# A change to a kernel

A Trainium2 kernel in Tile. Each change is traced through the code before it is run; then its result is given, and at the end why.

## The inputs

From the reference program:

~~~python
D_MODEL = 2048
BATCH = 1
SEQ = 512
DEPTH = 1
CHUNK = 64
D_MIX = D_MODEL
D_REC = D_MIX // 2
REC_BLOCKS = 8
REC_BLOCK_W = D_REC // REC_BLOCKS
CONV_W = 4
LRU_C = 8.0
D_ATT = D_MIX - D_REC
HEAD_DIM = 128
N_HEADS = D_ATT // HEAD_DIM
Q_BLOCK = 128
D_FF = -(-8 * D_MODEL // (3 * 256)) * 256
D_IN = 2 * D_REC + 3 * D_ATT + N_HEADS
EPS = 1e-6
kernel_name = "hymba_rglru_fox_adaln_block"
_drawn_inputs = setup_inputs
def setup_inputs(seed: int = 0) -> dict:
    key = jax.random.key(seed)
    ks = jax.random.split(key, 24)
    f32 = jnp.float32
    nrm = lambda k, shape, s: jax.random.normal(k, shape, f32) * s
    a0 = jax.random.uniform(ks[10], (DEPTH, D_REC), f32, 0.9, 0.999)
    return {
        'x': jax.random.normal(ks[0], (BATCH, SEQ, D_MODEL), f32),
        'c': jax.random.normal(ks[1], (BATCH, D_MODEL), f32),
        'w_ada': nrm(ks[2], (DEPTH, D_MODEL, 6 * D_MODEL), 0.5 * D_MODEL ** -0.5),
        'b_ada': nrm(ks[3], (DEPTH, 6 * D_MODEL), 0.02),
        'g_mix': 1.0 + nrm(ks[4], (DEPTH, D_MODEL), 0.02),
        'w_in': nrm(ks[5], (DEPTH, D_MODEL, D_IN), D_MODEL ** -0.5),
        'conv_w': nrm(ks[6], (DEPTH, CONV_W, D_REC), CONV_W ** -0.5),
        'conv_b': nrm(ks[7], (DEPTH, D_REC), 0.02),
        'w_gate_a': nrm(ks[8], (DEPTH, REC_BLOCKS, REC_BLOCK_W, REC_BLOCK_W), REC_BLOCK_W ** -0.5),
        'b_gate_a': nrm(ks[9], (DEPTH, D_REC), 0.02),
        'w_gate_x': nrm(ks[11], (DEPTH, REC_BLOCKS, REC_BLOCK_W, REC_BLOCK_W), REC_BLOCK_W ** -0.5),
        'b_gate_x': nrm(ks[12], (DEPTH, D_REC), 0.02),
        'lru_logit': jnp.log(a0) - jnp.log1p(-a0),
        'b_forget': 2.0 + nrm(ks[13], (DEPTH, N_HEADS), 0.5),
        'g_q': 1.0 + nrm(ks[14], (DEPTH, HEAD_DIM), 0.02),
        'g_k': 1.0 + nrm(ks[15], (DEPTH, HEAD_DIM), 0.02),
        'g_out_rec': 1.0 + nrm(ks[16], (DEPTH, D_REC), 0.02),
        'g_out_att': 1.0 + nrm(ks[17], (DEPTH, D_ATT), 0.02),
        'w_out': nrm(ks[18], (DEPTH, D_MIX, D_MODEL), D_MIX ** -0.5),
        'g_ffn': 1.0 + nrm(ks[19], (DEPTH, D_MODEL), 0.02),
        'w_up': nrm(ks[20], (DEPTH, D_MODEL, 2 * D_FF), D_MODEL ** -0.5),
        'w_down': nrm(ks[21], (DEPTH, D_FF, D_MODEL), D_FF ** -0.5),
    }
def setup_inputs(seed=0):
    import zlib
    import numpy as np
    out = dict(_drawn_inputs(seed))
    spreads = {}
    factors = {'g_mix': 8.0,
     'conv_b': 5.128,
     'b_gate_a': 25.655,
     'b_gate_x': 24.035,
     'g_q': 8.0,
     'g_k': 8.0,
     'g_out_rec': 25.243,
     'g_out_att': 24.831,
     'g_ffn': 8.0}
    for name, (base, spread) in spreads.items():
        noise = np.random.default_rng([zlib.crc32(name.encode()), seed]).standard_normal(out[name].shape)
        drawn = base * np.exp(spread * noise) if base else spread * noise
        out[name] = __import__('jax').numpy.asarray(drawn.astype(out[name].dtype))
    for name, factor in factors.items():
        out[name] = (out[name] * factor).astype(out[name].dtype)
    return out
~~~

## The kernel

This version passes the check below. Parts that the changes do not touch are left out, as marked.

~~~python
from contextlib import ExitStack
import concourse.bass as bass
import concourse.tile as tile
from concourse import mybir
from concourse.masks import make_identity
from concourse._compat import with_exitstack
F32 = mybir.dt.float32
F32R = mybir.dt.float32r
AF = mybir.ActivationFunctionType
ALU = mybir.AluOpType
AX = mybir.AxisListType
P = 128
D = 2048
S = 512
KT = D // P
NT = S // P
D_REC = 1024
NB = 8
NH = 8
DFF = 5632
FT = DFF // P
EPS = 1e-6
LRU_C = 8.0
GELU_C = 0.044715
GELU_S = 0.7978845608028654
HEAD_DIM = 128
NEG = -1.0e30
SH1, SC1, GT1, SH2, SC2, GT2 = range(6)
V_BADA, V_GMIX, V_GFFN = 0, 96, 112
V_CW, V_CB, V_BA, V_BX, V_LAM, V_GREC, V_GATT, V_GQ, V_GK = 128, 160, 168, 176, 184, 192, 200, 208, 209
NVEC = 210
AHEAD = 2000
RAW = 2
EVAC = 2500
MIX_STEPS = (12, 13, 14, 15)
FORGET_STEP = 4
MIXREC_STEPS = (1, 4)
R1STEP = (7, 9)
T_STEPS = ((10, 11, 13, 15), (0, 4, 9, 15))
YR0_AHEAD = 80
CARRY = (0, 0, 1, 1, 1, 3, 6)
WO_ADA = 5
H_ADA = (3, 4, 7, 10, 14)
HS_STEPS = (6, 7, 8, 9)
ADA_LATE = -300
SPILL_LATE = -900
PARTS = [24, 20]
HS = S // 2
NP = KT // 2
STD = 2
def R(ap):
    return ap.bitcast(F32R)
@with_exitstack
def block_kernel(ctx, tc, xT, crow, adaT, vecs, bfr, w1, wyr, wqkv0, wqkv, wgate, wout, wup0, wups, wdown, outT):
    nc = tc.nc
    PSUM = bass.MemoryType.PSUM
    cp = ctx.enter_context(tc.tile_pool(name="cp", bufs=1))
    wp = ctx.enter_context(tc.tile_pool(name="wp", bufs=3))
    ap_ = ctx.enter_context(tc.tile_pool(name="ap", bufs=2))
    pgp = ctx.enter_context(tc.tile_pool(name="pgp", bufs=1))
    sp = ctx.enter_context(tc.tile_pool(name="sp", bufs=4))
    psa = ctx.enter_context(tc.tile_pool(name="psa", bufs=4, space=PSUM))
    psm = ctx.enter_context(tc.tile_pool(name="psm", bufs=4, space=PSUM))
    drp = ctx.enter_context(tc.tile_pool(name="drp", bufs=1, space=bass.MemoryType.DRAM))
    TAGS = {"h": 32, "b": 16, "c": 16, "d": 4}
    def page(name, tag, shape=None):
        return pgp.tile(shape or [P, S], F32, tag=tag, name=name, bufs=TAGS[tag])
    def acc(name):
        return psa.tile([P, S], F32, tag="acc", name=name)
    def misc(name):
        return psm.tile([P, S], F32, tag="misc", name=name, bufs=3)
    def rgp(name):
        return psm.tile([P, S], F32, tag="rg", name=name, bufs=1)
    def small(w, name, bufs=4):
        return sp.tile([P, w], F32, tag=f"s{w}_{bufs}", name=name, bufs=bufs)
    c_b = cp.tile([P, D], F32, name="c_b")
    vec = cp.tile([P, NVEC], F32, name="vec")
    with tc.high_priority(offset=100000):
        cr = wp.tile([P, 2048], F32, tag="raw", name="cr", bufs=RAW)
        nc.sync.dma_start(out=cr[:1, 1024:2048], in_=crow[:, 1024:2048])
        nc.sync.dma_start(out=c_b[:, :1024], in_=crow[:, :1024].broadcast_to([P, 1024]))
        one = cp.tile([P, P], F32, name="ones")
        nc.vector.memset(one, 1.0)
        nc.scalar.activation(c_b[:, :1024], c_b[:, :1024], AF.Silu)
        for q in (2, 3):
            cs = slice(q * 512, (q + 1) * 512)
            pc = acc(f"cps{q}")
            nc.tensor.matmul(pc, lhsT=one[:1, :], rhs=cr[:1, cs], start=True, stop=True)
            nc.scalar.activation(c_b[:, cs], pc, AF.Silu)
        nc.sync.dma_start(out=vec, in_=vecs)
    ident = cp.tile([P, P], F32, name="ident")
    make_identity(nc, ident)
    ones = one
    mhalf = cp.tile([P, 8], F32, name="mhalf")
    nc.gpsimd.memset(mhalf, -0.5)
    dmask = cp.tile([P, P], F32, name="dmask")
# ... lines 97 to 99 left out
    ident_r = cp.tile([P, P], F32, name="ident_r")
    dmask_r = cp.tile([P, P], F32, name="dmask_r")
    nc.scalar.activation(R(ident_r), ident, AF.Copy)
    nc.scalar.activation(R(dmask_r), dmask, AF.Copy)
    triu = cp.tile([P, P], F32, name="triu")
    nc.gpsimd.affine_select(out=triu, in_=ones, pattern=[[1, P]], compare_op=ALU.is_ge,
                            fill=0.0, base=0, channel_multiplier=-1)
    bfb = cp.tile([P, NH], F32, name="bfb")
    nc.sync.dma_start(out=bfb, in_=bfr.broadcast_to([P, NH]))
    def vcol(base, i=0):
        return vec[:, base + i:base + i + 1]
    ada_acc = [cp.tile([P, 2, KT], F32, name=f"ada_acc{j}") for j in range(6)]
    mods = [cp.tile([P, KT], F32, name=f"mod{j}") for j in range(6)]
    def ada_block(j, i):
        for hf in range(2):
            t = ap_.tile([P, 1024], F32, tag="ada", name=f"ada{j}_{i}_{hf}")
            nc.sync.dma_start(out=t, in_=adaT[j * KT + i, :, hf * 1024:(hf + 1) * 1024])
            cs = c_b[:, hf * 1024:(hf + 1) * 1024]
            ac = ada_acc[j][:, hf, i:i + 1]
            nc.vector.scalar_tensor_tensor(out=t, in0=t, scalar=1.0, in1=cs, op0=ALU.mult, op1=ALU.mult, accum_out=ac)
    def ada_fast(j, i):
        for hf in range(2):
            cs = slice(hf * 1024, (hf + 1) * 1024)
            if hf:
                t = pgp.tile([P, 1024], F32, tag="qk", name=f"adf{j}_{i}", bufs=2)
            else:
                t = ap_.tile([P, 1024], F32, tag="ada", name=f"ada{j}_{i}")
            nc.sync.dma_start(out=t, in_=adaT[j * KT + i, :, cs])
            nc.vector.scalar_tensor_tensor(out=t, in0=t, scalar=1.0, in1=c_b[:, cs],
                                           op0=ALU.mult, op1=ALU.mult, accum_out=ada_acc[j][:, hf, i:i + 1])
    def ada_fin(j):
        nc.vector.tensor_add(mods[j], ada_acc[j][:, 0, :], ada_acc[j][:, 1, :])
        nc.vector.tensor_add(mods[j], mods[j], vec[:, V_BADA + j * KT:V_BADA + (j + 1) * KT])
    pending = []
    tail_lo = []
    def ada_some(n):
        with tc.high_priority(offset=ADA_LATE), tc.issue_after(tail_lo[-1]):
            for _ in range(n):
                if pending:
                    pending.pop(0)()
    def queue_ada(j, fin=None):
        for i in range(KT):
            pending.append(lambda j=j, i=i: ada_block(j, i))
        last = pending.pop()
        def tail():
            last()
            ada_fin(j)
            if fin:
                fin()
        pending.append(tail)
    def split_to(src, name, tag):
        hi, lo = page(name + "h", tag), page(name + "l", tag)
        nc.scalar.activation(R(hi), src, AF.Copy)
        nc.vector.tensor_sub(R(lo), src, hi)
        return hi, lo
    def wsplit(raw_ap, n, name):
        hi = wp.tile([P, 1024], F32, tag="whi", name=name + "h")
        lo = wp.tile([P, 1024], F32, tag="wlo", name=name + "l")
        nc.scalar.activation(R(hi[:, :n]), raw_ap, AF.Copy)
        tail_lo.append(nc.vector.tensor_sub(R(lo[:, :n]), raw_ap, hi[:, :n]).ins)
        return hi, lo
    def mm(ps, l, r, start, stop):
        nc.tensor.matmul(ps, lhsT=R(l), rhs=R(r), start=start, stop=stop)
    def stream(src, kts, width, name, raw_hook=None, ahead=AHEAD):
        for q in range(len(kts) // 4):
            with tc.high_priority(offset=ahead):
                raw = wp.tile([P, 2048], F32, tag="raw", name=f"{name}r{q}", bufs=RAW)
                nc.sync.dma_start(out=raw[:, :4 * width], in_=src[kts[q * 4] // 4])
            if raw_hook:
                raw_hook(q, raw)
            for hf in range(2):
                with tc.high_priority(offset=ahead):
                    hi, lo = wsplit(raw[:, hf * 2 * width:(hf + 1) * 2 * width], 2 * width, f"{name}{q}_{hf}")
                for k2 in range(2):
                    yield kts[q * 4 + hf * 2 + k2], hi[:, k2 * width:(k2 + 1) * width], lo[:, k2 * width:(k2 + 1) * width]
    def fm_group(src, kts, act, name, width=512, ps=None, hooks=None, **kw):
        nf = width // P
        if ps is None:
            ps = [acc(f"{name}p{f}") for f in range(nf)]
        for n, (kt, hi, lo) in enumerate(stream(src, kts, width, name, **kw)):
            ah, al = act[kt]
            for f in range(nf):
                fs = slice(f * P, (f + 1) * P)
                st, en = n == 0, n == len(kts) - 1
                mm(ps[f], hi[:, fs], ah, st, False)
                mm(ps[f], hi[:, fs], al, False, False)
                mm(ps[f], lo[:, fs], ah, False, en)
            for fn in hooks.get(n, ()) if hooks else ():
                fn()
        return ps
    def tm_group(src, act, name, width, hooks=None, **kw):
        ps = [acc(f"{name}p{t}") for t in range(NT)]
        for n, (kt, hi, lo) in enumerate(stream(src, list(range(KT)), width, name, **kw)):
            ah, al = act[kt]
            for t in range(NT):
                ts = slice(t * P, (t + 1) * P)
                st, en = n == 0, n == KT - 1
                mm(ps[t][:, :width], ah[:, ts], hi, st, False)
                mm(ps[t][:, :width], ah[:, ts], lo, False, False)
                mm(ps[t][:, :width], al[:, ts], hi, False, en)
            for fn in hooks.get(n, ()) if hooks else ():
                fn()
        return ps
    def rms_rstd(ssum, out, n, inv=None):
        nc.gpsimd.tensor_scalar(out=out, in0=ssum, scalar1=1.0 / n, scalar2=EPS, op0=ALU.mult, op1=ALU.add)
        if inv is not None:
            nc.gpsimd.tensor_copy(out=inv, in_=out)
        nc.gpsimd.tensor_tensor(out, out, mhalf[:, :out.shape[-1]], ALU.pow)
        if inv is not None:
            nc.gpsimd.tensor_mul(inv, inv, out)
    def rstd_parts(ssq, n, name, inv=None, times=None, bank=None):
        tok = small(NT, name + "t")
        bank = bank or rgp
        def sums():
            ps = bank(name + "a")
            for t in range(NT):
                nc.tensor.matmul(ps[:, t:t + 1], lhsT=ssq[:, t * P:(t + 1) * P], rhs=ones[:, 0:1], start=True, stop=True)
            nc.vector.tensor_copy(out=tok, in_=ps[:, :NT])
            rms_rstd(tok, tok, n, inv)
            if times is not None:
                nc.gpsimd.tensor_mul(tok, tok, times)
        def spread():
            pb = bank(name + "b")
            for t in range(NT):
                nc.tensor.matmul(pb[:, t * P:(t + 1) * P], lhsT=tok[:, t:t + 1].broadcast_to([P, P]), rhs=ident,
                                 start=True, stop=True)
            out = cp.tile([P, S], F32, name=name, tag="rstd_b", bufs=2)
            nc.scalar.activation(out, pb, AF.Copy)
            return out
        return sums, spread
    def rstd_bcast(*a, **kw):
        sums, spread = rstd_parts(*a, **kw)
        sums()
        return spread()
    def square_acc(ssq, src, first, name, tag):
        if first:
            nc.scalar.activation(ssq, src, AF.Square)
        else:
            sq = page(name, tag)
            nc.scalar.activation(sq, src, AF.Square)
            nc.vector.tensor_add(ssq, ssq, sq)
    def log1p_exp(dst, z, w, name):
        e = small(w, name + "e", 2)
        s = small(w, name + "s", 2)
        q = small(w, name + "q", 2)
        nc.scalar.activation(e, z, AF.Abs)
        nc.scalar.activation(e, e, AF.Exp, scale=-1.0)
        nc.vector.tensor_scalar_add(s, e, 2.0)
        nc.vector.reciprocal(s, s)
        nc.vector.tensor_mul(s, s, e)
        nc.vector.tensor_mul(q, s, s)
        nc.vector.tensor_scalar(out=dst, in0=q, scalar1=2.0 / 15.0, scalar2=2.0 / 13.0, op0=ALU.mult, op1=ALU.add)
        for k in (11, 9, 7, 5, 3, 1):
            nc.vector.tensor_mul(dst, dst, q)
            nc.vector.tensor_scalar_add(dst, dst, 2.0 / k)
        nc.vector.tensor_mul(dst, dst, s)
    ssq_x = cp.tile([P, S], F32, name="ssq_x", tag="ssq", bufs=2)
    bg = cp.tile([P, KT], F32, name="bg")
    nc.vector.tensor_scalar_add(bg, vec[:, V_BADA + SC1 * KT:V_BADA + (SC1 + 1) * KT], 1.0)
    def load_x(kt, name):
        t = ap_.tile([P, S], F32, tag="x", name=f"{name}{kt}", bufs=2)
        nc.sync.dma_start(out=t, in_=xT[kt])
        return t
    A = []
# ... lines 264 to 266 left out
    def w1_loads(kt):
        ada_fast(SC1, kt)
        xt = page(f"x{kt}", "b")
        nc.sync.dma_start(out=xt, in_=xT[kt])
        xs.append(xt)
        raws = [page(f"w1r{kt}_{i}", "d") for i in range(2)]
        for i in range(2):
            nc.sync.dma_start(out=raws[i], in_=w1[kt][:, i * 512:(i + 1) * 512])
        return xt, raws
    for kt in range(KT):
# ... lines 277 to 281 left out
        a = cp.tile([P, 1], F32, name=f"A{kt}")
        nc.vector.scalar_tensor_tensor(out=a, in0=ada_acc[SC1][:, 0, kt:kt + 1], scalar=ada_acc[SC1][:, 1, kt:kt + 1],
                                       in1=bg[:, kt:kt + 1], op0=ALU.add, op1=ALU.add)
        nc.vector.tensor_mul(a, a, vcol(V_GMIX, kt))
        A.append(a)
        h, l = page(f"hph{kt}", "h"), page(f"hpl{kt}", "h")
        nc.scalar.activation(R(h), xt, AF.Copy, scale=a)
        nc.vector.scalar_tensor_tensor(out=R(l), in0=xt, scalar=a, in1=h, op0=ALU.mult, op1=ALU.subtract)
        hp.append((h, l))
        wh = wp.tile([P, 1024], F32, tag="whi", name=f"w1h{kt}")
        wl = wp.tile([P, 1024], F32, tag="wlo", name=f"w1l{kt}")
# ... lines 293 to 297 left out
        for f in range(8):
            fs = slice(f * P, (f + 1) * P)
            mm(w1ps[f], wh[:, fs], h, kt == 0, False)
            mm(w1ps[f], wh[:, fs], l, False, False)
            mm(w1ps[f], wl[:, fs], h, False, kt == KT - 1)
    xr = [None] * 8
    for f in (4, 5, 6, 7, 0, 1, 2, 3):
        t = page(f"xr{f}", "c")
        if f % 2:
            nc.vector.tensor_copy(out=t, in_=w1ps[f])
        else:
            nc.scalar.activation(t, w1ps[f], AF.Copy)
        xd = drp.tile([P, S], F32, name=f"xrd{f}")
        with tc.high_priority(offset=SPILL_LATE):
            nc.sync.dma_start(out=xd, in_=t)
        xr[f] = xd
    rstd_x = rstd_bcast(ssq_x, D, "rstd_x", bank=acc)
    hs_ = []
    sh1 = []
    def make_h(kt):
        s1 = cp.tile([P, 1], F32, name=f"sh1_{kt}")
        nc.vector.scalar_tensor_tensor(out=s1, in0=ada_acc[SH1][:, 0, kt:kt + 1], scalar=ada_acc[SH1][:, 1, kt:kt + 1],
                                       in1=vcol(V_BADA + SH1 * KT, kt), op0=ALU.add, op1=ALU.add)
        sh1.append(s1)
        t = xs[kt]
        nc.vector.scalar_tensor_tensor(out=t, in0=t, scalar=A[kt], in1=rstd_x, op0=ALU.mult, op1=ALU.mult)
        h, l = page(f"hh{kt}", "h"), page(f"hl{kt}", "h")
        nc.scalar.activation(R(h), t, AF.Identity, bias=s1)
        nc.vector.scalar_tensor_tensor(out=R(l), in0=t, scalar=s1, in1=h, op0=ALU.add, op1=ALU.subtract)
        hs_.append((h, l))
    def sh1_block(kt):
        ada_fast(SH1, kt)
        make_h(kt)
    hk0 = {}
    for kt in range(10):
        hk0.setdefault(kt * 8 // 5, []).append(lambda kt=kt: sh1_block(kt))
    yr0 = fm_group(wyr[0], list(range(KT)), hp, "yr0", hooks=hk0, ahead=YR0_AHEAD,
                   ps=[misc(f"yr0p{f}") for f in range(3)] + [rgp("yr0p3")])
    yr = []
    for f in range(4):
        t = page(f"yr{f}", "c")
        nc.vector.tensor_mul(t, yr0[f], rstd_x)
        yd = drp.tile([P, S], F32, name=f"yrd{f}")
        with tc.high_priority(offset=SPILL_LATE):
            nc.sync.dma_start(out=yd, in_=t)
        yr.append(yd)
    queue_ada(GT1)
    queue_ada(SC2)
    queue_ada(SH2)
    queue_ada(GT2)
    def add(hooks, n, *fns):
        hooks.setdefault(n, []).extend(fns)
        return hooks
    def ada1():
        ada_some(1)
    cum = cp.tile([P, NT, NH], F32, name="cum")
    cum_d = drp.tile([NT * NH, P], F32, name="cum_d")
    y_att = [None] * NH
    ssq_att = None
    def forget(ps):
        z = cp.tile([P, NT * NH], F32, name="z")
        z3 = z.rearrange("p (t h) -> p t h", t=NT)
        for t in range(NT):
            nc.vector.tensor_add(z3[:, t, :], ps[t][:, 384:392], bfb)
        def rest():
            lf = cp.tile([P, NT * NH], F32, name="lf")
            log1p_exp(lf, z, NT * NH, "lf")
            nc.vector.scalar_tensor_tensor(out=lf, in0=z, scalar=0.0, in1=lf, op0=ALU.min, op1=ALU.subtract)
            pc = rgp("pc")
            nc.tensor.matmul(pc[:, 0:32], lhsT=triu, rhs=lf, start=True, stop=True)
            nc.tensor.matmul(pc[:, 32:64], lhsT=ones, rhs=lf, start=True, stop=True)
            tot = cp.tile([P, 2, 32], F32, name="tot")
            nc.vector.tensor_copy(out=tot.rearrange("p a b -> p (a b)"), in_=pc[:, 0:64])
            cumf = cum.rearrange("p t h -> p (t h)")
            nc.vector.tensor_copy(out=cumf[:, 0:8], in_=tot[:, 0, 0:8])
            run = tot[:, 1, 0:8]
            for t in range(1, NT):
                nc.vector.tensor_add(cumf[:, t * 8:(t + 1) * 8], tot[:, 0, t * 8:(t + 1) * 8], run)
                if t < NT - 1:
                    nc.vector.tensor_add(tot[:, 1, t * 8:(t + 1) * 8], tot[:, 1, t * 8:(t + 1) * 8], run)
                    run = tot[:, 1, t * 8:(t + 1) * 8]
            pt = rgp("pt")
            nc.tensor.transpose(out=pt[:32, :P], in_=cumf, identity=ident)
            ct = cp.tile([P, P], F32, name="ct")
            nc.vector.tensor_copy(out=ct[:32, :], in_=pt[:32, :P])
            nc.sync.dma_start(out=cum_d, in_=ct[:32, :])
        return rest
    cum_v = cum_d.rearrange("(t h) p -> h t p", h=NH)
    gqs = cp.tile([P, 1], F32, name="gqs")
    nc.vector.tensor_scalar_mul(gqs, vcol(V_GQ), HEAD_DIM ** -0.5)
    def head_evac(h, ps):
        qk = pgp.tile([P, NT, 2 * P], F32, tag="qk", name=f"qk{h}", bufs=2)
        v = page(f"v{h}", "d", [P, NT, P])
        for t in range(NT):
            if t % 2:
                nc.vector.tensor_copy(out=qk[:, t, :], in_=ps[t][:, 0:256])
            else:
                nc.scalar.activation(qk[:, t, :], ps[t][:, 0:256], AF.Copy)
            nc.scalar.activation(v[:, t, :], ps[t][:, 256:384], AF.Copy)
        return qk[:, :, 0:P], qk[:, :, P:2 * P], v
    def attention(h, q, k, v):
        st = {}
        def stats():
            ss = small(8, f"ss{h}")
            for a, z in ((0, q), (1, k)):
                sq = page(f"sq{h}_{a}", "b", [P, NT, P])
                nc.scalar.activation(sq, z, AF.Square)
                nc.vector.tensor_reduce(out=ss[:, 4 * a:4 * a + 4], in_=sq, axis=AX.X, op=ALU.add)
            rms_rstd(ss, ss, HEAD_DIM)
            for a, z in ((0, q), (1, k)):
                nc.vector.tensor_tensor(z, z, ss[:, 4 * a:4 * a + 4].unsqueeze(2).broadcast_to([P, NT, P]), ALU.mult)
        def qk_t():
            qkT = []
            for a, z, g in ((0, q, gqs), (1, k, vcol(V_GK))):
# ... lines 412 to 415 left out
                nc.scalar.activation(zt, pt, AF.Copy, scale=g)
                qkT.append(zt)
            st["qk"] = qkT
            cb = ap_.tile([P, NT, P], F32, tag="cb", name=f"cb{h}", bufs=1)
# ... lines 420 to 422 left out
            for b in range(NT):
                n = (b + 1) * P
                bt = page(f"bt{h}_{b}", "b")
                nc.scalar.activation(bt[:, :n], cbf[:, :n], AF.Identity, scale=-1.0, bias=cum[:, b, h:h + 1])
                st["p"].append(bt)
        def score(b):
            qT, kT = st["qk"]
            n = (b + 1) * P
            bs = slice(b * P, n)
            ps = misc(f"s{h}_{b}")
            nc.tensor.matmul(ps[:, :n], lhsT=qT[:, bs], rhs=kT[:, :n], start=True, stop=False)
            mm(ps[:, bs], ident_r, dmask_r, False, True)
            p = st["p"][b]
            nm, sm = small(1, f"nm{h}_{b}"), small(1, f"sm{h}_{b}")
# ... lines 437 to 441 left out
        def pt_(kb):
            pt = misc(f"pt{h}_{kb}")
            ks = slice(kb * P, (kb + 1) * P)
            for b in range(kb, NT):
                nc.tensor.transpose(out=pt[:, b * P:(b + 1) * P], in_=st["p"][b][:, ks], identity=ident)
            qs = slice(kb * P, S)
            pT = page(f"pT{h}_{kb}", "b")
            nc.scalar.activation(pT[:, qs], pt[:, qs], AF.Copy)
            st[kb] = pT
        def pv(kb):
# ... lines 452 to 456 left out
            if kb == NT - 1:
                if h == NH - 1:
                    y = pgp.tile([P, 1024], F32, tag="qk", name=f"ya{h}", bufs=2)[:, :S]
# ... lines 460 to 465 left out
                else:
                    y_att[h] = drp.tile([P, S], F32, name=f"yad{h}")
                    nc.sync.dma_start(out=y_att[h], in_=y)
        L = lambda f, *a: (lambda: f(*a))
        return [L(stats), L(qk_t), L(score, 0), L(score, 1), L(score, 2), L(score, 3),
                L(pt_, 0), L(pt_, 1), L(pv, 0), L(pt_, 2), L(pv, 1), L(pt_, 3), L(pv, 2), L(pv, 3)]
    spn = cp.tile([P, NB], F32, name="spn")
    zl = cp.tile([P, NB], F32, name="zl")
    hs = [None] * NB
    def gelu2(y, name, tag):
        w = page(name, tag)
        nc.scalar.activation(w, y, AF.Square)
        nc.vector.scalar_tensor_tensor(out=w, in0=w, scalar=1.0 / GELU_C, in1=y, op0=ALU.add, op1=ALU.mult)
        nc.scalar.activation(w, w, AF.Tanh, scale=GELU_C * GELU_S)
        nc.vector.scalar_tensor_tensor(out=w, in0=w, scalar=1.0, in1=y, op0=ALU.add, op1=ALU.mult)
        return w
    nc.vector.tensor_scalar_mul(zl, vec[:, V_LAM:V_LAM + NB], -1.0)
    def make_spn():
        log1p_exp(spn, zl, NB, "spn")
        nc.vector.scalar_tensor_tensor(out=spn, in0=zl, scalar=0.0, in1=spn, op0=ALU.max, op1=ALU.add)
        nc.vector.tensor_scalar_mul(spn, spn, -LRU_C)
    bin_ = cp.tile([P, 12], F32, name="bin")
    ba = []
    def bias_in(kt):
        if kt == 0:
            ba.extend(page(f"ba{j}", "c") for j in range(3))
        for j, sd in enumerate((w1[kt][:, :512], w1[kt][:, 512:],
                                wyr[0][kt // 4][:, (kt % 4) * 512:(kt % 4 + 1) * 512])):
            src = ap_.tile([P, S], F32, tag="x", name=f"bw{kt}_{j}", bufs=2)
            nc.sync.dma_start(out=src, in_=sd)
            s1 = sh1[kt]
            if kt == 0:
                nc.vector.tensor_scalar_mul(ba[j], src, s1)
            else:
                nc.vector.scalar_tensor_tensor(out=ba[j], in0=src, scalar=s1, in1=ba[j], op0=ALU.mult, op1=ALU.add)
    def bias_sum():
        ps = rgp("binp")
        for f in range(12):
            nc.tensor.matmul(ps[:, f:f + 1], lhsT=ba[f // 4][:, (f % 4) * P:(f % 4 + 1) * P], rhs=ones[:, 0:1],
                             start=True, stop=True)
        nc.vector.tensor_copy(out=bin_, in_=ps[:, :12])
    def rec_pair(ns):
        X, U, GP, RG, IG, last = {}, {}, {}, {}, {}, {}
        PG = []
        def conv(n):
            x = page(f"xrl{n}", "c")
            nc.sync.dma_start(out=x, in_=xr[n])
            X[n] = x
            nc.vector.tensor_mul(x, x, rstd_x)
            nc.scalar.activation(x, x, AF.Identity, bias=bin_[:, n:n + 1])
            u = page(f"u{n}", "c")
            nc.scalar.activation(u, x, AF.Identity, scale=vcol(V_CW, n * 4 + 3), bias=vcol(V_CB, n))
            for j in (1, 2, 3):
                nc.vector.scalar_tensor_tensor(out=u[:, j:], in0=x[:, :S - j], scalar=vcol(V_CW, n * 4 + 3 - j),
                                               in1=u[:, j:], op0=ALU.mult, op1=ALU.add)
            U[n] = u
            gw = page(f"gw{n}", "c", [P, 256])
            nc.sync.dma_start(out=gw, in_=wgate[n])
            GP[n] = gw
        def gate(n, a):
            ps = rgp(f"gp{n}_{a}") if len(PG) == 3 else misc(f"gp{n}_{a}")
            cs = slice(a * P, (a + 1) * P)
            nc.tensor.matmul(ps, lhsT=GP[n][:, cs], rhs=U[n], start=True, stop=True)
            PG.append(ps)
        def gates():
            for n in ns:
                for a in range(2):
                    g = page(f"g{n}_{a}", "c")
                    last["sig"] = nc.scalar.activation(g, PG.pop(0), AF.Sigmoid, bias=vcol(V_BA + a * NB, n))
                    (RG, IG)[a][n] = g
            with tc.issue_after(last["sig"].ins):
                for n in ns:
                    nc.scalar.activation(X[n], RG[n], AF.Tanh, scale=spn[:, n:n + 1])
                for n in ns:
                    last["exp"] = nc.scalar.activation(RG[n], RG[n], AF.Exp, scale=spn[:, n:n + 1])
            for n in ns:
                nc.vector.tensor_mul(IG[n], IG[n], U[n])
            for n in ns:
                nc.vector.tensor_mul(U[n], RG[n], RG[n])
                nc.vector.scalar_tensor_tensor(out=X[n], in0=U[n], scalar=1.0, in1=X[n], op0=ALU.add, op1=ALU.mult)
        def scan():
            with tc.issue_after(last["exp"].ins):
                for n in ns:
                    nc.scalar.activation(X[n], X[n], AF.Sqrt, scale=-1.0)
            for n in ns:
                nc.vector.tensor_mul(IG[n], IG[n], X[n])
            for n in ns:
                nc.vector.tensor_tensor_scan(out=U[n], data0=RG[n], data1=IG[n], initial=0.0, op0=ALU.mult, op1=ALU.add)
                hs[n] = U[n]
        def finish():
            for n in ns:
                if n < 4:
                    yl = page(f"yrl{n}", "c")
                    nc.sync.dma_start(out=yl, in_=yr[n])
                    nc.scalar.activation(yl, yl, AF.Identity, bias=bin_[:, 8 + n:9 + n])
                    rec_out(n, gelu2(yl, f"ge{n}", "c"))
                else:
                    hs[n] = drp.tile([P, S], F32, name=f"hsd{n}")
                    nc.sync.dma_start(out=hs[n], in_=U[n])
        L = lambda f, *a: (lambda: f(*a))
        n0, n1 = ns
        return [L(conv, n0), L(conv, n1), L(gate, n0, 0), L(gate, n0, 1), L(gate, n1, 0), L(gate, n1, 1), L(gates), L(scan), L(finish)]
    ssq_att = cp.tile([P, S], F32, name="ssq_att", tag="ssq", bufs=2)
    ssq_rec = cp.tile([P, S], F32, name="ssq_rec", tag="ssq", bufs=2)
    def rec_out(n, g):
        y = hs[n]
        nc.vector.scalar_tensor_tensor(out=y, in0=g, scalar=0.5, in1=y, op0=ALU.mult, op1=ALU.mult)
        square_acc(ssq_rec, y, n == 0, f"sqr{n}", "c")
        if n < 4:
            hs[n] = drp.tile([P, S], F32, name=f"yrecd{n}")
            nc.sync.dma_start(out=hs[n], in_=y)
        else:
            hs[n] = y
    ATT_STEPS = (None, 6, 8, 8, 9, 9, 12, 12, 13, 13, 14, 14, 15, 15)
    LAST_STEPS = (None, 3, 5, 5, 6, 6, 9, 9, 10, 10, 13, 13, 13, 13)
    REC_STEPS = (4, 8)
    carry = []
    hk0 = {}
    for i in range(6):
        add(hk0, i * 2, lambda i=i: sh1_block(10 + i))
    ps = tm_group(wqkv0, hs_, "h0", 392, hooks=hk0)
    frest = None
    for h in range(NH):
        with tc.high_priority(offset=EVAC):
            ev = head_evac(h, ps)
        if h == 0:
            frest = forget(ps)
            make_spn()
        att = attention(h, *ev)
        att[0]()
        hk = {}
        for n, f in zip(CARRY, carry):
            add(hk, n, f)
        carry = []
        if h == 0:
            add(hk, FORGET_STEP, frest)
        for n, f in zip((ATT_STEPS if h < NH - 1 else LAST_STEPS)[1:], att[1:]):
            add(hk, n, f)
        if h < 2:
            for kt in range(8):
                add(hk, kt * 2, lambda kt=kt + 8 * h: bias_in(kt))
        if h == 2:
            add(hk, 1, bias_sum)
        if 2 <= h < 6:
            rp = rec_pair((2 * h - 4, 2 * h - 3))
            for n, f in zip(REC_STEPS, rp):
                add(hk, n, f)
            carry = rp[len(REC_STEPS):]
        if h >= 2:
            for n in H_ADA:
                add(hk, n, ada1)
        if h < NH - 1:
            ps = tm_group(wqkv[h], hs_, f"h{h + 1}", 384, hooks=hk)
    add(hk, 8, ada1)
    att_rms = cp.tile([P, NT], F32, name="att_rms")
    mix = [None] * KT
    def reload(src, name):
        t = ap_.tile([P, S], F32, tag="x", name=name, bufs=2)
        nc.sync.dma_start(out=t, in_=src)
        return t
    def mix_att(i):
        y = reload(y_att[i], f"yal{i}") if i < NH - 1 else y_att[i]
        h, l = page(f"mx{8 + i}h", "b"), page(f"mx{8 + i}l", "b")
        g = vcol(V_GATT, i)
        nc.scalar.activation(R(h), y, AF.Copy, scale=g)
        nc.vector.scalar_tensor_tensor(out=R(l), in0=y, scalar=g, in1=h, op0=ALU.mult, op1=ALU.subtract)
        mix[8 + i] = (h, l)
    def load_hs(n):
        t = page(f"hsl{n}", "c")
        nc.sync.dma_start(out=t, in_=hs[n])
        hs[n] = t
    for i in range(4):
        add(hk, HS_STEPS[i], lambda i=i: load_hs(4 + i))
        add(hk, MIX_STEPS[i], lambda i=i: mix_att(i))
    yr1 = fm_group(wyr[1], list(range(KT)), hs_, "yr1", hooks=hk)
    for i in range(4, NH):
        mix_att(i)
    gy = []
    for f in range(4):
# ... lines 645 to 649 left out
        nc.vector.scalar_tensor_tensor(out=w, in0=w, scalar=1.0, in1=g, op0=ALU.add, op1=ALU.mult)
        gy.append(w)
    for f in range(4):
        rec_out(4 + f, gy[f])
# ... lines 654 to 656 left out
    def mix_sums():
        att_sums()
        rec_sums()
    def mix_rec():
        st_att.append(att_spread())
        ratio = rec_spread()
        for i in range(NB):
            y = reload(hs[i], f"hsr{i}") if i < 4 else hs[i]
            nc.vector.scalar_tensor_tensor(out=y, in0=y, scalar=vcol(V_GREC, i), in1=ratio, op0=ALU.mult, op1=ALU.mult)
            mix[i] = split_to(y, f"mx{i}", "h")
    def bank(i, f, name):
        return acc(name) if i % 2 == 0 else (misc(name) if f < 3 else rgp(name))
    korder = list(range(8, 16)) + list(range(8))
    a2 = cp.tile([P, KT], F32, name="a2")
    hr = []
    a2_done = []
    def with_a2():
        if not a2_done:
            while len(pending) > KT:
                ada_some(1)
            nc.vector.scalar_tensor_tensor(out=a2, in0=mods[SC2], scalar=1.0, in1=vec[:, V_GFFN:V_GFFN + KT], op0=ALU.add, op1=ALU.mult)
            a2_done.append(1)
    def make_hr(kt):
        h, l = page(f"hrh{kt}", "h"), page(f"hrl{kt}", "h")
        s = a2[:, kt:kt + 1]
        nc.scalar.activation(R(h), x1[kt], AF.Copy, scale=s)
        nc.vector.scalar_tensor_tensor(out=R(l), in0=x1[kt], scalar=s, in1=h, op0=ALU.mult, op1=ALU.subtract)
        hr.append((h, l))
    ssq_1 = cp.tile([P, S], F32, name="ssq_1", tag="ssq", bufs=2)
    x1 = [None] * KT
    late = []
    def x1_fin(t, kt):
        xt = load_x(kt, "x3_")
        nc.vector.scalar_tensor_tensor(out=t, in0=t, scalar=mods[GT1][:, kt:kt + 1], in1=xt, op0=ALU.mult, op1=ALU.add)
        square_acc(ssq_1, t, kt == 0, f"sq1_{kt}", "d")
    for g in range(4):
        hk = {}
        for n in range(WO_ADA):
            add(hk, 16 * n // WO_ADA, ada1)
        if g == 0:
            add(hk, MIXREC_STEPS[0], mix_sums)
            add(hk, MIXREC_STEPS[1], mix_rec)
        for n, fn in zip((5, 7, 9, 11), late):
            add(hk, n, fn)
        late = []
        ps = fm_group(wout[g], korder, mix, f"wo{g}", hooks=hk, ps=[bank(g, f, f"wo{g}p{f}") for f in range(4)])
        for f in range(4):
            kt = g * 4 + f
# ... lines 705 to 713 left out
            if g < 3:
                late.append(lambda t=t, kt=kt: x1_fin(t, kt))
            else:
                square_acc(ssq_1, t, kt == 0, f"sq1_{kt}", "d")
            if g == 3:
                with_a2()
            if g == 3 and f == 0:
                for k2 in range(12):
                    make_hr(k2)
            if g == 3:
                make_hr(kt)
    r1 = []
    x1d = [None] * KT
    T = {p: [None] * NP for p in range(1, 8)}
    b11 = []
    t_tags = ["b"] * 14 + ["h"] * 28 + ["h"] * 4 + ["b"] * 2 + ["c"] * 8
    def make_h2(kt):
        t = ap_.tile([P, S], F32, tag="x", name=f"h2x{kt}", bufs=2)
        nc.vector.scalar_tensor_tensor(out=t, in0=x1[kt], scalar=a2[:, kt:kt + 1], in1=r1[0], op0=ALU.mult, op1=ALU.mult)
        nc.scalar.activation(t, t, AF.Identity, bias=mods[SH2][:, kt:kt + 1])
        x1d[kt] = drp.tile([P, S], F32, name=f"x1d{kt}")
        nc.sync.dma_start(out=x1d[kt], in_=x1[kt])
        return t
    def t_split(src, name):
        hi, lo = page(name + "h", t_tags.pop(0)), page(name + "l", t_tags.pop(0))
        nc.scalar.activation(R(hi), src, AF.Copy)
        nc.vector.tensor_sub(R(lo), src, hi)
        return hi, lo
    def make_t(j):
# ... lines 743 to 748 left out
        if j % 2 == 0:
            b11[:] = [page(f"tb{j}h", t_tags.pop(0)), page(f"tb{j}l", t_tags.pop(0))]
        cs = slice((j % 2) * HS, (j % 2 + 1) * HS)
        hi, lo = b11[0][:, cs], b11[1][:, cs]
# ... lines 753 to 755 left out
        for (pa, pb), src, nm in (((2, 3), t2, "tc"), ((5, 6), ta, "td"), ((7, 4), tb, "te")):
# ... lines 757 to 759 left out
    def up_bias(q, raw, acc_):
        for k in range(4):
            kt = q * 4 + k
            src = raw[:, k * 512:(k + 1) * 512]
            s2 = mods[SH2][:, kt:kt + 1]
            if kt == 0:
                nc.vector.tensor_scalar_mul(acc_, src, s2)
            else:
                nc.vector.scalar_tensor_tensor(out=acc_, in0=src, scalar=s2, in1=acc_, op0=ALU.mult, op1=ALU.add)
    actd = []
    def spill_act(src, f):
        hi, lo = page(f"ach{f}", "c"), page(f"acl{f}", "c")
        nc.scalar.activation(R(hi), src, AF.Copy)
        nc.vector.tensor_sub(R(lo), src, hi)
        d = drp.tile([2, P, S], F32, name=f"actd{f}")
        nc.sync.dma_start(out=d[0], in_=hi)
        nc.sync.dma_start(out=d[1], in_=lo)
        actd.append(d)
    def up_out(gi, ps, bup, fs):
        for f in fs:
            t, t2 = page(f"sg{gi}_{f}", "d"), page(f"su{gi}_{f}", "d")
            nc.vector.tensor_mul(t, ps[f], r1[0])
            nc.scalar.activation(t, t, AF.Silu, bias=bup[:, f:f + 1])
            nc.vector.tensor_mul(t2, ps[2 + f], r1[0])
            nc.vector.scalar_tensor_tensor(out=t, in0=t2, scalar=bup[:, 2 + f:3 + f], in1=t, op0=ALU.add, op1=ALU.mult)
            spill_act(t, 2 * gi + f)
    def up_fin(gi, ps, bu_acc):
        bup = cp.tile([P, 4], F32, name=f"bup{gi}")
        pb = acc(f"bup_p{gi}") if gi % 2 else misc(f"bup_p{gi}")
        for f in range(4):
            nc.tensor.matmul(pb[:, f:f + 1], lhsT=bu_acc[:, f * P:(f + 1) * P], rhs=ones[:, 0:1], start=True, stop=True)
        with tc.high_priority(offset=600):
            nc.vector.tensor_copy(out=bup, in_=pb[:, :4])
        return lambda: up_out(gi, ps, bup, range(2))
    for gi in range(STD):
        hk = {}
        if gi == 0:
            r1_sums, r1_spread = rstd_parts(ssq_1, D, "rstd_1")
            add(hk, R1STEP[0], r1_sums)
            add(hk, R1STEP[1], lambda: r1.append(r1_spread()))
        for j in range(4):
            add(hk, T_STEPS[gi][j], lambda j=j + 4 * gi: make_t(j))
        bu_acc = cp.tile([P, S], F32, name=f"bu_acc{gi}", tag="rstd_b", bufs=2)
        ps = fm_group(wup0[gi], list(range(KT)), hr, f"up{gi}", hooks=hk, raw_hook=lambda q, raw: up_bias(q, raw, bu_acc),
                      ps=[bank(gi, f, f"up{gi}p{f}") for f in range(4)])
        up_last = up_fin(gi, ps, bu_acc)
        if gi < STD - 1:
            up_last()
    def fast_chunk(f, c):
        nm = f"uq{f}_{c}"
        with tc.high_priority(offset=AHEAD):
            if c:
                ra = pgp.tile([P, 1024], F32, tag="qk", name=nm + "ra", bufs=2)
                rb = ap_.tile([P, 1024], F32, tag="ada", name=nm + "rb")
            else:
                raw = wp.tile([P, 2048], F32, tag="raw", name=nm + "r", bufs=RAW)
# ... lines 816 to 824 left out
            nc.vector.tensor_sub(R(lo), a22, hi)
            out.append((4, hi, lo))
            nc.vector.tensor_add(a22, a21, a22)
            nc.vector.tensor_sub(a21, a11, a21)
# ... lines 829 to 838 left out
    for f in range(2 * STD, FT):
        ps = [bank(f, b, f"uf{f}p{b}") for b in range(4)]
        m = {p: ps[b][:, h * HS:(h + 1) * HS] for p, (b, h) in where.items()}
        for c in range(2):
            for p, hi, lo in fast_chunk(f, c):
                for k in range(4):
                    th, tl = T[p][c * 4 + k]
                    ks = slice(k * P, (k + 1) * P)
                    for n, (w, x) in enumerate(((hi, th), (hi, tl), (lo, th))):
                        first, last = c + k + n == 0, c == 1 and k == 3 and n == 2
                        nc.tensor.matmul(m[p], lhsT=R(w[:, ks]), rhs=R(x), start=first and p in opens, stop=last,
                                         skip_group_check=True)
            if f == 2 * STD and c == 0:
                up_last()
        g, u = page(f"ug{f}", "c"), page(f"uu{f}", "c")
        w1_, w2_ = (ap_.tile([P, S], F32, tag="x", name=f"uw{f}_{i}", bufs=2) for i in range(2))
# ... lines 855 to 865 left out
    dtags = ["b"] * 7 + ["h"] * 16 + ["b"] + ["c"] * 8 + ["b"] * 7 + ["h"] * 5
    dn_a = [None] * KT
    f0 = 0
    for pi, part in enumerate(PARTS):
        act = []
        for f in range(f0, f0 + part):
            hi, lo = page(f"adh{f}", dtags[f]), page(f"adl{f}", dtags[f])
            nc.sync.dma_start(out=hi, in_=actd[f][0])
            nc.sync.dma_start(out=lo, in_=actd[f][1])
            act.append((hi, lo))
        last = pi == len(PARTS) - 1
        for g in range(4):
            src = wdown[g, f0 // 4:(f0 + part) // 4]
            ps = [bank(g + pi, f, f"dn{pi}_{g}p{f}") for f in range(4)]
            hk = {}
            if not last:
                for n in (4, 9, 14, 19):
                    add(hk, n, ada1)
            ends = last and g == 3
            head = part - 4 if ends else part
# ... lines 886 to 894 left out
            for f in range(4):
# ... lines 896 to 902 left out
                if not last:
                    t = page(f"dnt{kt}", "d")
                    nc.scalar.activation(t, ps[f], AF.Copy)
                    dn_a[kt] = drp.tile([P, S], F32, name=f"dna{kt}")
# ... lines 907 to 917 left out
def _pieces(w):
    import numpy as np
    k, n = w.shape
    return np.ascontiguousarray(w.reshape(k // 512, 4, 128, n).transpose(0, 2, 1, 3)).reshape(k // 512, 128, 4 * n)
def _quads(w):
    import numpy as np
    q = w.reshape(2, 4, 2, 128, 2, 44, 128)[..., 2 * STD:, :].transpose(5, 0, 3, 4, 2, 1, 6)
    g = [q[:, :, :, 0, 0], q[:, :, :, 0, 1], q[:, :, :, 1, 1], q[:, :, :, 1, 0]]
    return np.ascontiguousarray(np.stack(g, axis=3)).reshape(44 - 2 * STD, 2, 128, 2048)
def kernel(**inputs):
# ... lines 928 to 958 left out
    for name, a in arrays.items():
        a = np.ascontiguousarray(a)
        ins["in_" + name] = a
        args.append(nc.dram_tensor("in_" + name, a.shape, mybir.dt.from_np(a.dtype), kind="ExternalInput").ap())
    args.append(nc.dram_tensor("out_T", (16, 128, 512), F32, kind="ExternalOutput").ap())
# ... lines 964 to 969 left out
~~~

## The check

Each version is built for the chip and then run in the instruction-level simulator with its race detector on. The run must end, and the outputs must be finite and agree with the reference within bounds. A version can fail by a data race, a semaphore race, a deadlock, NaN or inf, wrong values, a read of memory that it has not written, or a refusal by the build. The simulator fills memory that was never written with NaN and refuses most reads of bytes that still belong to an earlier tile. Tile gives a tile its slot at its first write; tiles of one tag take their slots in the order in which the code first writes them, while other ready work may be reordered; a deadlock over slots is found when the kernel is built. The race detector takes semaphore waits and drains, with what follows from them, as order. Queue order serves between TensorE's matmuls and transposes, except in the row-tile case below; on another engine it does not order a compute instruction's write after an earlier compute instruction's read, whatever the distance. It also counts as data races, when nothing orders them, two engines on one PSUM bank and 32-partition quadrant, reads included; two matmuls from different row tiles of one tiling mode into one bank and quadrant; and two Pool instructions in which different Q7 cores both read or both write the same 16 partitions, the cores being counted from each operand's start partition. A wait on an engine's compute instruction covers its earlier compute instructions. Most reads of SBUF or PSUM bytes last written under another tensor's name are refused, padding included.

## Change 1, to the kernel above

~~~diff
--- before.py
+++ after.py
@@ -38,7 +38,7 @@
 R1STEP = (7, 9)
 T_STEPS = ((10, 11, 13, 15), (0, 4, 9, 15))
 YR0_AHEAD = 80
-CARRY = (0, 0, 1, 1, 1, 3, 6)
+CARRY = (0, 0, 1, 1, 1, 3, 3, 6)
 WO_ADA = 5
 H_ADA = (3, 4, 7, 10, 14)
 HS_STEPS = (6, 7, 8, 9)
@@ -110,10 +110,18 @@
         return vec[:, base + i:base + i + 1]
     ada_acc = [cp.tile([P, 2, KT], F32, name=f"ada_acc{j}") for j in range(6)]
     mods = [cp.tile([P, KT], F32, name=f"mod{j}") for j in range(6)]
+    ada_ready = {}
+    def ada_load(j, i):
+        ts = [ap_.tile([P, 1024], F32, tag="ada", name=f"ada{j}_{i}_{hf}") for hf in range(2)]
+        for hf in range(2):
+            nc.sync.dma_start(out=ts[hf], in_=adaT[j * KT + i, :, hf * 1024:(hf + 1) * 1024])
+        ada_ready[j, i] = ts
     def ada_block(j, i):
+        if (j, i) not in ada_ready:
+            ada_load(j, i)
+        ts = ada_ready.pop((j, i))
         for hf in range(2):
-            t = ap_.tile([P, 1024], F32, tag="ada", name=f"ada{j}_{i}_{hf}")
-            nc.sync.dma_start(out=t, in_=adaT[j * KT + i, :, hf * 1024:(hf + 1) * 1024])
+            t = ts[hf]
             cs = c_b[:, hf * 1024:(hf + 1) * 1024]
             ac = ada_acc[j][:, hf, i:i + 1]
             nc.vector.scalar_tensor_tensor(out=t, in0=t, scalar=1.0, in1=cs, op0=ALU.mult, op1=ALU.mult, accum_out=ac)
@@ -132,21 +140,23 @@
         nc.vector.tensor_add(mods[j], mods[j], vec[:, V_BADA + j * KT:V_BADA + (j + 1) * KT])
     pending = []
     tail_lo = []
-    def ada_some(n):
+    def ada_some(n, ahead=True):
         with tc.high_priority(offset=ADA_LATE), tc.issue_after(tail_lo[-1]):
             for _ in range(n):
                 if pending:
-                    pending.pop(0)()
+                    pending.pop(0)[1]()
+                    if ahead and pending:
+                        ada_load(*pending[0][0])
     def queue_ada(j, fin=None):
         for i in range(KT):
-            pending.append(lambda j=j, i=i: ada_block(j, i))
-        last = pending.pop()
+            pending.append(((j, i), lambda j=j, i=i: ada_block(j, i)))
+        at, last = pending.pop()
         def tail():
             last()
             ada_fin(j)
             if fin:
                 fin()
-        pending.append(tail)
+        pending.append((at, tail))
     def split_to(src, name, tag):
         hi, lo = page(name + "h", tag), page(name + "l", tag)
         nc.scalar.activation(R(hi), src, AF.Copy)
@@ -359,6 +369,7 @@
         z3 = z.rearrange("p (t h) -> p t h", t=NT)
         for t in range(NT):
             nc.vector.tensor_add(z3[:, t, :], ps[t][:, 384:392], bfb)
+        tot = cp.tile([P, 2, 32], F32, name="tot")
         def rest():
             lf = cp.tile([P, NT * NH], F32, name="lf")
             log1p_exp(lf, z, NT * NH, "lf")
@@ -366,7 +377,6 @@
             pc = rgp("pc")
             nc.tensor.matmul(pc[:, 0:32], lhsT=triu, rhs=lf, start=True, stop=True)
             nc.tensor.matmul(pc[:, 32:64], lhsT=ones, rhs=lf, start=True, stop=True)
-            tot = cp.tile([P, 2, 32], F32, name="tot")
             nc.vector.tensor_copy(out=tot.rearrange("p a b -> p (a b)"), in_=pc[:, 0:64])
             cumf = cum.rearrange("p t h -> p (t h)")
             nc.vector.tensor_copy(out=cumf[:, 0:8], in_=tot[:, 0, 0:8])
@@ -376,12 +386,14 @@
                 if t < NT - 1:
                     nc.vector.tensor_add(tot[:, 1, t * 8:(t + 1) * 8], tot[:, 1, t * 8:(t + 1) * 8], run)
                     run = tot[:, 1, t * 8:(t + 1) * 8]
+        def rest2():
+            cumf = cum.rearrange("p t h -> p (t h)")
             pt = rgp("pt")
             nc.tensor.transpose(out=pt[:32, :P], in_=cumf, identity=ident)
             ct = cp.tile([P, P], F32, name="ct")
             nc.vector.tensor_copy(out=ct[:32, :], in_=pt[:32, :P])
             nc.sync.dma_start(out=cum_d, in_=ct[:32, :])
-        return rest
+        return rest, rest2
     cum_v = cum_d.rearrange("(t h) p -> h t p", h=NH)
     gqs = cp.tile([P, 1], F32, name="gqs")
     nc.vector.tensor_scalar_mul(gqs, vcol(V_GQ), HEAD_DIM ** -0.5)
@@ -486,18 +498,25 @@
         nc.vector.tensor_scalar_mul(spn, spn, -LRU_C)
     bin_ = cp.tile([P, 12], F32, name="bin")
     ba = []
+    bias_src = {}
+    def bias_load(n):
+        kt, j = divmod(n, 3)
+        if kt < KT:
+            sd = (w1[kt][:, :512], w1[kt][:, 512:], wyr[0][kt // 4][:, (kt % 4) * 512:(kt % 4 + 1) * 512])[j]
+            bias_src[n] = ap_.tile([P, S], F32, tag="x", name=f"bw{kt}_{j}", bufs=2)
+            nc.sync.dma_start(out=bias_src[n], in_=sd)
     def bias_in(kt):
         if kt == 0:
             ba.extend(page(f"ba{j}", "c") for j in range(3))
-        for j, sd in enumerate((w1[kt][:, :512], w1[kt][:, 512:],
-                                wyr[0][kt // 4][:, (kt % 4) * 512:(kt % 4 + 1) * 512])):
-            src = ap_.tile([P, S], F32, tag="x", name=f"bw{kt}_{j}", bufs=2)
-            nc.sync.dma_start(out=src, in_=sd)
-            s1 = sh1[kt]
+            bias_load(0)
+            bias_load(1)
+        for j in range(3):
+            src, s1 = bias_src.pop(3 * kt + j), sh1[kt]
             if kt == 0:
                 nc.vector.tensor_scalar_mul(ba[j], src, s1)
             else:
                 nc.vector.scalar_tensor_tensor(out=ba[j], in0=src, scalar=s1, in1=ba[j], op0=ALU.mult, op1=ALU.add)
+            bias_load(3 * kt + j + 2)
     def bias_sum():
         ps = rgp("binp")
         for f in range(12):
@@ -507,10 +526,13 @@
     def rec_pair(ns):
         X, U, GP, RG, IG, last = {}, {}, {}, {}, {}, {}
         PG = []
+        def fetch(n):
+            X[n] = page(f"xrl{n}", "c")
+            nc.sync.dma_start(out=X[n], in_=xr[n])
+            GP[n] = page(f"gw{n}", "c", [P, 256])
+            nc.sync.dma_start(out=GP[n], in_=wgate[n])
         def conv(n):
-            x = page(f"xrl{n}", "c")
-            nc.sync.dma_start(out=x, in_=xr[n])
-            X[n] = x
+            x = X[n]
             nc.vector.tensor_mul(x, x, rstd_x)
             nc.scalar.activation(x, x, AF.Identity, bias=bin_[:, n:n + 1])
             u = page(f"u{n}", "c")
@@ -519,9 +541,6 @@
                 nc.vector.scalar_tensor_tensor(out=u[:, j:], in0=x[:, :S - j], scalar=vcol(V_CW, n * 4 + 3 - j),
                                                in1=u[:, j:], op0=ALU.mult, op1=ALU.add)
             U[n] = u
-            gw = page(f"gw{n}", "c", [P, 256])
-            nc.sync.dma_start(out=gw, in_=wgate[n])
-            GP[n] = gw
         def gate(n, a):
             ps = rgp(f"gp{n}_{a}") if len(PG) == 3 else misc(f"gp{n}_{a}")
             cs = slice(a * P, (a + 1) * P)
@@ -552,11 +571,16 @@
             for n in ns:
                 nc.vector.tensor_tensor_scan(out=U[n], data0=RG[n], data1=IG[n], initial=0.0, op0=ALU.mult, op1=ALU.add)
                 hs[n] = U[n]
+        YL = {}
+        def fetch_y():
+            for n in ns:
+                if n < 4:
+                    YL[n] = page(f"yrl{n}", "c")
+                    nc.sync.dma_start(out=YL[n], in_=yr[n])
         def finish():
             for n in ns:
                 if n < 4:
-                    yl = page(f"yrl{n}", "c")
-                    nc.sync.dma_start(out=yl, in_=yr[n])
+                    yl = YL[n]
                     nc.scalar.activation(yl, yl, AF.Identity, bias=bin_[:, 8 + n:9 + n])
                     rec_out(n, gelu2(yl, f"ge{n}", "c"))
                 else:
@@ -564,7 +588,7 @@
                     nc.sync.dma_start(out=hs[n], in_=U[n])
         L = lambda f, *a: (lambda: f(*a))
         n0, n1 = ns
-        return [L(conv, n0), L(conv, n1), L(gate, n0, 0), L(gate, n0, 1), L(gate, n1, 0), L(gate, n1, 1), L(gates), L(scan), L(finish)]
+        return [L(fetch, n0), L(fetch, n1), L(conv, n0), L(conv, n1), L(gate, n0, 0), L(gate, n0, 1), L(gate, n1, 0), L(gate, n1, 1), L(gates), L(scan), L(fetch_y), L(finish)]
     ssq_att = cp.tile([P, S], F32, name="ssq_att", tag="ssq", bufs=2)
     ssq_rec = cp.tile([P, S], F32, name="ssq_rec", tag="ssq", bufs=2)
     def rec_out(n, g):
@@ -578,7 +602,7 @@
             hs[n] = y
     ATT_STEPS = (None, 6, 8, 8, 9, 9, 12, 12, 13, 13, 14, 14, 15, 15)
     LAST_STEPS = (None, 3, 5, 5, 6, 6, 9, 9, 10, 10, 13, 13, 13, 13)
-    REC_STEPS = (4, 8)
+    REC_STEPS = (0, 3, 5, 9)
     carry = []
     hk0 = {}
     for i in range(6):
@@ -598,7 +622,8 @@
             add(hk, n, f)
         carry = []
         if h == 0:
-            add(hk, FORGET_STEP, frest)
+            add(hk, FORGET_STEP, frest[0])
+            add(hk, FORGET_STEP + 2, frest[1])
         for n, f in zip((ATT_STEPS if h < NH - 1 else LAST_STEPS)[1:], att[1:]):
             add(hk, n, f)
         if h < 2:
@@ -673,7 +698,7 @@
     def with_a2():
         if not a2_done:
             while len(pending) > KT:
-                ada_some(1)
+                ada_some(1, False)
             nc.vector.scalar_tensor_tensor(out=a2, in0=mods[SC2], scalar=1.0, in1=vec[:, V_GFFN:V_GFFN + KT], op0=ALU.add, op1=ALU.mult)
             a2_done.append(1)
     def make_hr(kt):
~~~

### Trace

1. The diff, hunk by hunk.
 - `CARRY` grows from 7 to 8 entries.
 - `ada_load` and `ada_ready` are new. Two [P,1024] tiles of tag "ada" (pool `ap_`, bufs=2) are loaded apart from the arithmetic in `ada_block`.
 - `ada_some(n, ahead=True)` calls `ada_load(*pending[0][0])` after each popped block. `pending` entries become `((j,i), fn)`.
 - `forget` splits into `rest` and `rest2`, and `tot` is created earlier (pool `cp`).
 - `bias_load` fetches two sources ahead, tag "x", bufs=2.
 - `rec_pair` gains `fetch` and `fetch_y` (tag "c", 16 slots). The returned list has 12 items and `REC_STEPS` has 4.
 - The forget hooks now stand at steps 4 and 6.
 - `with_a2` calls `ada_some(1, False)`.

2. `forget`. For h == 0, `add(hk, FORGET_STEP, frest[0])` is step 4 and `frest[1]` is step 6. `ATT_STEPS[1]` is 6, so `qk_t` also runs at step 6. Does it come before `cum_d` is written? `add` extends the list in call order, and `frest[1]` is added before the attention loop. `rest2` therefore traces its DMA into `cum_d` first, and Tile derives the dependency. `cum` and `tot` are written in `rest` before `rest2` transposes `cumf`. `tot` gets its slot at its first write, in `rest`. The "rg" tiles `pc` and `pt` follow each other in the old order. Nothing breaks here.

3. `bias_load`. At kt=0, loads 0 and 1 fill both "x" slots.
 - The j=0 step reads source 0, then `bias_load(2)` takes that slot. Source 1 is read, then load 3 follows.
 - Middle, kt=7 (last of h=0): sources 21, 22 and 23 are read and 23, 24 and 25 loaded. At h=1, kt=8 pops 24, which exists.
 - Last, kt=15: sources 45 to 47 are read; loads 48 and 49 give kt=16, and `if kt < KT` skips them.
 - Every read of a slot precedes the next write of that slot. The next printed users of tag "x" are `reload` calls hooked into yr1, after the queue is empty. The order holds.

4. `rec_pair`. `zip(REC_STEPS, rp)` takes fetch n0 at 0, fetch n1 at 3, conv n0 at 5 and conv n1 at 9. `rp[4:]` is 4 gates, `gates`, `scan`, `fetch_y` and `finish`: eight items against the eight of `CARRY`. The last lands at step 6. `X[n]` and `GP[n]` are set by `fetch` before `conv` and `gate`. `YL[n]` is set at step 3, before `finish`. At h=2, `bias_sum` at step 1 writes `bin_` before `conv` reads it at step 5.

5. Are there enough "c" slots? In a middle head, h=3, the old pair holds xrl, u and gw twice (6). `fetch` n0 adds 2 at step 0 (8). `gates` adds four g pages (12), while the old gw pages are released by the gate matmuls (10). `fetch` n1 and `fetch_y` bring the count to about 14 before further releases, and `scan` frees the X, RG and IG pages. `finish` adds gelu and square pages after those releases. At h=2 the three `ba` pages take the place of the old pair and go at `bias_sum`. The count stays within 16.

6. `ada_some`, first trip: at h=2, step 3, `pending[0]` is (GT1,0). It is not in `ada_ready`, so `ada_load` fills both "ada" slots and the two `scalar_tensor_tensor` instructions read them. Then `ada_load(GT1,1)` takes both slots as those reads finish. From here on, after every call, both slots of the tag belong to a block not yet consumed. Question: does any other user of tag "ada" come between one call and the next?

7. Users of the tag: `ada_fast`, and `fast_chunk` with c=1: `rb = ap_.tile([P, 1024], F32, tag="ada", name=nm + "rb")`. The last `ada_fast` calls come through `sh1_block(10 + i)` in the h0 group, before the first `ada_some`; they are clear. `fast_chunk` runs for f = 4 to 43, between the up groups and the down projection. What is in the slots by then has to be counted.

8. Count of calls with ahead=True, against 4·16 = 64 queued blocks:
 - `H_ADA` has 5 steps, for h = 2 to 7; the `hk` of h=7 goes to yr1. That is 30.
 - `add(hk, 8, ada1)` makes 31.
 - Four `wout` groups with `WO_ADA = 5` at steps 0, 3, 6, 9 and 12, all below 16, make 51.
 - 13 blocks remain. The popped 51 are GT1, SC2 and SH2 (48) and GT2 blocks 0, 1 and 2.
 - In `with_a2`, `while len(pending) > KT` tests 13 > 16, so the loop with `ahead=False` never runs.

 The count agrees with the down part: its first pass has 4 groups with hooks at 4, 9, 14 and 19, 16 calls for 13 blocks, guarded by `if pending`.

9. So call 51, at step 12 of `wo3`, ends with `ada_load(GT2, 3)`. Its two tiles fill both slots. Their only readers are the instructions of `ada_block(GT2,3)`, traced at the next `ada_some`. The `hk` of the printed up groups holds only `r1_sums`, `r1_spread` and `make_t` hooks (`make_t` is partly left out). The next printed call is step 4 of down group 0 in pass 0, after all 40 turns of the `fast_chunk` loop.

10. Can `rb` get a slot? Tiles of one tag are first written in code order, so the rb tile of f=4, c=1 comes after the two GT2 tiles and needs one of them released. The release needs the `scalar_tensor_tensor` of down step 4. Could that be issued early, since its data are ready? `tc.issue_after(tail_lo[-1])` orders it behind, on VectorE, the latest `wsplit` subtraction, which in the down group belongs to a down weight piece. That subtraction reads a tile of tag "raw", bufs=2, which follows all 40 `fast_chunk(f, 0)` tiles of that tag.

11. Can those 40 raw tiles pass while c=1 waits? The rest of `fast_chunk` is partly left out, but the outer ring is printed. `for p, hi, lo in fast_chunk(f, c)` feeds matmuls into `m[p]`, and the PSUM tiles of f=4 finish only with `c == 1`. `bank(f, ...)` alternates between four "acc" tiles and three "misc" plus one "rg". Hence f=6 needs the "acc" tiles of f=4 back, and those wait for c=1 products made from `rb`. The c=0 pieces of f=6 therefore cannot be consumed by matmuls, and piece and raw slots are finite against the 38 turns still ahead. The down raw tile, the down `wsplit`, the GT2 product, the "ada" slot and `rb` form a closed ring. Priorities such as `AHEAD` do not change the order of first writes in a tag.

12. Remaining places. `tail` still runs `ada_fin(j)` at i = 15, and the tuple form is unpacked consistently by `pop(0)[1]()`. The product writes in place over `t` with `in0=t`, as before, with legal SBUF operands. The loads issue on `nc.sync`, so the VectorE edge in `ada_some` does not order them; tile dependencies do. No new PSUM bank or semaphore appears.

13. Weighing. The "x" and "c" prefetches, the hook counts and the split of `forget` all hold. The prefetch of GT2 block 3 holds both "ada" slots across the whole `fast_chunk` loop, and its reader stands behind that loop. This follows from tag order together with the `tc.issue_after` edge on every schedule, so the slot allocation is expected to find a cycle at build time, before any values exist. The remaining doubt lies in the left-out lines of the `wout` and `fast_chunk` sections. Forecast: deadlock over slots.

Verdict before the run: it deadlocks (chance of passing: 4 in 100).

### Result

The version deadlocked.

~~~text
DeadlockException: Deadlock detected!
Tile uq6_1ra_8096 (needed by I-8099, InstDMACopy from kernel.py::843) is waiting for a slot of tag 'qk' of pool 'pgp' (bufs=2); all of that tag's slots are held by uq4_1ra_7616, uq5_1ra_7856.
Tile uq4_1rb_7617 (needed by I-7618, InstDMACopy from kernel.py::842) is waiting for a slot of tag 'ada' of pool 'ap' (bufs=2); all of that tag's slots are held by ada5_3_0_6528, ada5_3_1_6529.
Tile adh0_17105 (needed by I-17107, InstDMACopy from kernel.py::898) is waiting for a slot of tag 'b' of pool 'pgp' (bufs=16); all of that tag's slots are held by tb0h_6880, tb0l_6881, tc0h_6884, tc0l_6885, tc1h_6926, tc1l_6927, td0h_6888, td0l_6889, td1h_6930, td1l_6931, td6h_7344, td6l_7345, te0h_6892, te0l_6893, te1h_6934, te1l_6935.
Tile uq7_0r_8229 (needed by I-8230, InstDMACopy from kernel.py::842) is waiting for a slot of tag 'raw' of pool 'wp' (bufs=2); all of that tag's slots are held by uq5_0r_7749, uq6_0r_7989.
If the tiles on a line above must be live at the same time, raise bufs= for their tag or give some of them another tag.
  line 989, in kernel: with tile.TileContext(nc) as tc:
~~~

## Trying a fix

Steps 9 to 11 found it: ada5_3_0 and ada5_3_1 are the GT2 block 3 tiles that call 51 preloads, and uq4_1rb waits for them. The qk, raw and b lines follow from that ring. The last `wout` call must skip its preload.

~~~diff
--- before.py
+++ after.py
@@ -718,5 +718,5 @@
         hk = {}
         for n in range(WO_ADA):
-            add(hk, 16 * n // WO_ADA, ada1)
+            add(hk, 16 * n // WO_ADA, ada1 if (g, n) != (3, WO_ADA - 1) else lambda: ada_some(1, False))
         if g == 0:
             add(hk, MIXREC_STEPS[0], mix_sums)
~~~

Call 51 now consumes GT2 block 2 and loads nothing, so both "ada" slots come free before `fast_chunk`. Down step 4 loads block 3 itself, since it is absent from `ada_ready`; the 13 remaining blocks still end within the 16 calls of pass 0. No tile is added. A fault in left-out down lines or a race that the build stop hid remains possible, but the "x", "c" and forget counts hold. Chance of passing: 92 in 100.

The patched version passed the check.

The run confirms that skipping one preload breaks the ring, and it shows no second fault; the patched version was not run on a chip. The patch cures the fault and adds no order. It gives up the early load for block 3 of GT2, which is now loaded in the call that consumes it. The printed code shows no other place to mend. The change's other hunks passed together; none was tested alone.

## Why change 1 failed

A load placed ahead keeps its slot until its reader has run, and tiles of one tag are first written in code order. So, where no other slot of the tag can come free, that reader must not wait, directly or through other instructions, for a later user of the tag. The rule comes from the stated check. Before the change, `ada_block` traced each load and its reader in the same call, so no block held an "ada" slot for a reader in a later call.

On a chip. The build stops while the instructions are being ordered, so no program exists and nothing reaches a chip.

The trace in hindsight. Steps 8 to 11 decided it: the count of 51, GT2 block 3 in both "ada" slots, and `rb` blocked behind a reader that waits on down weights. The message confirms the holders and the waiting tile; it lists slot waits only, so the closing of the ring through the down weights rests on the code, in which the call of the down group is left out.

Step 6 is false in "after every call, both slots of the tag belong to a block not yet consumed": the load needs `ahead` and a non-empty `pending`, so the call that pops the last block loads nothing.

Step 11 placed the stall at "acc" banks for f=6; the message names no PSUM tag. `uq5_0r` is still held, and the banks of f=5 are not those of f=4, so the loop had stopped at f=5 before the banks of f=6 mattered. Besides "ada" the message shows waits for "qk", "b" and "raw", the last of which step 11 also named. Step 5's "about 14" was an estimate, and steps 9 and 11 met left-out lines of `make_t` and `fast_chunk`; the first result settles the forecast in spite of them.

To carry over. When a load is moved ahead of its use in a tag with few slots, count which load is outstanding at the end of each phase, and check whether another user of that tag must be first written before the outstanding tile's reader can issue.
